# A change to a kernel

A Trainium2 kernel in raw Bass. Each change is traced through the code before it is run; then its result is given, and at the end why.

## The inputs

From the reference program:

~~~python
D_MODEL = 1024
BATCH = 1
SEQ = 1024
DEPTH = 1
D_MIX = D_MODEL
D_PLE = 256
DA = D_MIX // 2
HA = 4
DA_V = DA // HA
DA_QK = DA_V // 2
DB = D_MIX - DA
HB = 16
DB_H = DB // HB
D_IN = 3 * DA + 3 * DB
GRID_W = 64
WIN_R = 8
WIN_C = 16
Q_COLS = 16
K_COLS = 32
ROPE_THETA = 10000.0
EPS = 1e-6
Q_BLOCK = 128
NEG = -1e30
N_GROUPS = 4
EXPERTS_PER_GROUP = 8
N_EXPERTS = N_GROUPS * EXPERTS_PER_GROUP
TOP_K = 2
D_EXPERT = 512
MOE_BLOCK = 128
DEPTH_2 = 2
CHUNK = 64
D_MIX_2 = D_MODEL
D_RET = D_MIX_2 // 2
D_SB = D_MIX_2 - D_RET
RET_HEADS = 4
RET_HEAD_DIM = D_RET // RET_HEADS
SB_HEADS = 8
SB_HEAD_DIM = D_SB // SB_HEADS
ROPE_BASE = 10000.0
ADA_SCALE = 0.2
SPLIT_SIZES = [D_RET] * 4 + [D_SB] * 4
D_IN_2 = sum(SPLIT_SIZES)
_drawn_inputs = setup_inputs
def setup_inputs(seed=0):
    out = dict(first_inputs(seed))
    for name, value in second_inputs(seed + 1).items():
        if name != "x":
            out[name + "_2"] = value
    return out
def setup_inputs(seed=0):
    import zlib
    import numpy as np
    out = dict(_drawn_inputs(seed))
    spreads = {}
    factors = {'g_qa': 2.821,
     'g_ka': 2.707,
     'lam_q1': 2.734,
     'lam_k2': 6.045,
     'g_sub': 3.097,
     'g_qb': 8.0,
     'g_kb': 8.0,
     'rpb': 3.646,
     'g_ffn': 2.7,
     'g_plg': 8.0,
     'g_ple': 6.71,
     'norm_g_2': 8.0,
     'b_ada_2': 4.494,
     'final_g_2': 2.797}
    for name, (base, spread) in spreads.items():
        noise = np.random.default_rng([zlib.crc32(name.encode()), seed]).standard_normal(out[name].shape)
        drawn = base * np.exp(spread * noise) if base else spread * noise
        out[name] = __import__('jax').numpy.asarray(drawn.astype(out[name].dtype))
    for name, factor in factors.items():
        out[name] = (out[name] * factor).astype(out[name].dtype)
    return out
~~~

## The kernel

This version passes the check below. Parts that the changes do not touch are left out, as marked.

~~~python
import concourse.bass as bass
import numpy as np
from concourse import mybir
from contextlib import ExitStack
F = mybir.dt.float32
R = mybir.dt.float32r
BF = mybir.dt.bfloat16
I32 = mybir.dt.int32
ACT = mybir.ActivationFunctionType
ALU = mybir.AluOpType
X = mybir.AxisListType.X
P = 128
SEQ = 1024
DM = 1024
NT = SEQ // P
KT = DM // P
CH = 512
EPS = 1e-6
BIG = 1e30
class Scope:
    def __init__(self, nc, tag, stack):
        self.nc, self.tag, self.stack = nc, tag, stack
# ... lines 23 to 27 left out
    def sb(self, name, shape, dt=F):
        return self.stack.enter_context(self.nc.sbuf_tensor(f"{self.tag}_{name}", shape, dt))
    def sem(self, name):
        self.handles.append(self.nc.alloc_semaphore(name=f"{self.tag}_{name}"))
        return self.handles[-1]
    def pool_sem(self, name):
        return self.nc.alloc_semaphore(name=f"{self.tag}_{name}")
    def sems(self, name, n):
        return [self.sem(f"{name}{i}") for i in range(n)]
    def pool_sems(self, name, n):
        return [self.pool_sem(f"{name}{i}") for i in range(n)]
    def block(self):
        return self.stack.enter_context(self.nc.Block())
def row_to_all(row, n):
    return row.rearrange("(a n) -> a n", a=1).to_broadcast([P, n])
# ... lines 43 to 50 stand in the diff
    head = head and [head[o] for o in order]
    head_gain = {c: head_gain[o] for c, o in enumerate(order) if head_gain and o in head_gain}
    norm = gain is not None
# ... lines 54 to 64 left out
    with ExitStack() as stack:
        s = Scope(nc, tag, stack)
        x = k.x
        xh = s.sb("xh", [P, KT, SEQ], R)
        xl = s.sb("xl", [P, KT, SEQ], R)
# ... lines 70 to 76 stand in the diff
        raw_loaded, stored, extra_loaded = (s.sems(n, 2) for n in ("raw_loaded", "stored", "extra_loaded"))
        rows_loaded, consts_loaded = s.sem("rows_loaded"), s.sem("consts_loaded")
        early_loads = k.early_loads + (opening is not None)
        x_ss, x_ms, x_sd, x_rs, x_scaled, x_ready, x_turned, x_hi, x_lo = (s.sem(n) for n in (
            "x_ss", "x_ms", "x_sd", "x_rs", "x_scaled", "x_ready", "x_turned", "x_hi", "x_lo"))
        w_hi, w_lo, product, out_ready = (s.sem(n) for n in ("w_hi", "w_lo", "product", "out_ready"))
        t_hi, t_lo = s.sem("t_hi"), s.sem("t_lo")
        rows, consts = [], []
# ... lines 85 to 119 left out
                gate_b = s.sb("gate", [P, DM])
# ... lines 121 to 134 left out
        def _(sp):
# ... lines 136 to 141 left out
            for to, of in consts:
                sp.dma_start(to, of).then_inc(consts_loaded, 16)
            sp.dma_start(raw[1][:], w_v[:, :, columns(1)]).then_inc(raw_loaded[1], 16)
            def load_extra(c, t, p):
                rows = bass.ds(t * P, P)
                sp.dma_start(rt[p][:], resid[rows, columns(c)]).then_inc(extra_loaded[p], 16)
                if times is not None:
                    sp.dma_start(tt[p][:], times[rows, columns(c)]).then_inc(extra_loaded[p], 16)
            def tile(c, t, p, ahead):
                sp.wait_ge(out_ready, c * NT + t + 1)
                sp.dma_start(dst[bass.ds(t * P, P), columns(c)], out[p][:]).then_inc(stored[p], 16)
                if extras and ahead is not None:
                    load_extra(*ahead, p)
            def save(t):
                sp.wait_ge(f_ready, t + 1)
                sp.dma_start(final[1][t * P:(t + 1) * P, :], fx[t % FB][:]).then_inc(f_saved[t % FB], 16)
            if extras:
# ... lines 159 to 164 stand in the diff
                    sp.dma_start(raw[c % 2][:], w_v[:, :, columns(c + 2)]).then_inc(raw_loaded[c % 2], 16)
                elif c + 2 == C and after is not None:
                    sp.wait_ge(w_lo, KT * (C - 1) - DONE)
                    load_early(sp, k, *after)
# ... lines 169 to 183 left out
            for p in range(2):
                sp.wait_ge(stored[p], 16 * stored_chunks * NT // 2)
# ... lines 186 to 192 stand in the diff
                    pool.wait_ge(x_turned, 2 * j + p + 1)
                    pool.dma_start(x[p][:, 0:NK * P], src[bass.ds((2 * j + p + 2) * P, P), 0:NK * P]).then_inc(x_loaded[p], 16)
            if final is not None:
                pool.wait_ge(x_turned, NT)
                for t in range(NT):
                    pool.wait_ge(stored[t % 2], 16 * ((C - 1) * NT // 2 + t // 2 + 1))
                    if t >= FB:
                        pool.wait_ge(f_saved[t % FB], 16 * (t // FB))
                    pool.dma_start(fx[t % FB][:], dst[t * P:(t + 1) * P, :]).then_inc(f_loaded[t % FB], 16)
            if begin:
                pool.wait_ge(x_turned, NT)
                if norm:
                    pool.wait_ge(x_ready, NT)
                for to, row in zip(k.rows, begin):
                    pool.dma_start(to[:], row_to_all(row, DM)).then_inc(k.rows_begun, 16)
# ... lines 208 to 212 left out
        def _(act):
# ... lines 214 to 227 left out
            def take_turned(half):
                if turned is not None:
                    cols = slice(half * CH, (half + 1) * CH)
# ... lines 231 to 458 left out
        def _(pe):
            def turn(t):
# ... lines 461 to 468 stand in the diff
                    last = pe.transpose(psT[p][:, kt * P:(kt + 1) * P], x[p][:, kt * P:(kt + 1) * P], k.ident[:])
                last.then_inc(x_turned, 1)
# ... lines 471 to 514 left out
N_EXPERTS = N_GROUPS * PER_GROUP
# ... lines 516 to 520 left out
LAYERS = 2
D_PLE = 256
def router_phase(nc, k, src, gain, w_rg, w_re, consts, logit_fold, token_ids, p_src, w_ple, g_ple, ple, ahead_of_experts):
    NL = N_GROUPS + N_EXPERTS
    XB = NT
    KP = D_PLE // P
    rev, thresholds, block_no = consts[0:8], consts[8:8 + THRESHOLDS], consts[8 + THRESHOLDS:8 + THRESHOLDS + MAX_BLOCKS]
    with ExitStack() as stack:
# ... lines 529 to 533 left out
        HALF = P // 2
        w_group, w_expert, wr = s.sb("w_group", [P, KT, N_GROUPS]), s.sb("w_expert", [P, KT, N_EXPERTS]), s.sb("wr", [P, KT, HALF])
        halves, fold = [s.sb(f"halves{p}", [P, P]) for p in range(2)], s.sb("fold", [P, NL])
# ... lines 537 to 546 left out
        gmax, gsum, gate, kmax = (s.sb(n, [P, NT]) for n in ("gmax", "gsum", "gate", "kmax"))
# ... lines 548 to 557 left out
        blocks, upto, first = (s.sb(n, [P, N_EXPERTS]) for n in ("blocks", "upto", "first"))
# ... lines 559 to 575 left out
        x_loaded, x_stored = s.pool_sems("x_loaded", XB), s.pool_sems("x_stored", XB)
        gain_loaded, weights_loaded = s.sem("gain_loaded"), s.sem("weights_loaded")
        consts_loaded, cleared, spare_written = (s.sem(n) for n in ("consts_loaded", "cleared", "spare_written"))
        scattered, spare_h_written = s.pool_sem("scattered"), s.pool_sem("spare_h_written")
        x_ss, x_ms, x_sd, x_rs, x_ready, x_turned, x_out, logits = (s.sem(n) for n in (
            "x_ss", "x_ms", "x_sd", "x_rs", "x_ready", "x_turned", "x_out", "logits"))
# ... lines 582 to 852 left out
def expert_phase(nc, k, w1, w3, w2, h, after):
    HK = KT // 2
    YK = D_EXPERT // P
# ... lines 856 to 858 left out
    HM, YM = D_EXPERT // 4 * 3, DM // 4 * 3
    HQ, YQ = D_EXPERT // 4, DM // 4
    with ExitStack() as stack:
# ... lines 862 to 876 left out
        idx_loaded, row_loaded, gathered, stored = (s.pool_sem(n) for n in ("idx_loaded", "row_loaded", "gathered", "stored"))
        y_copied = s.sem("y_copied")
        h_used, y_used, x_turned, x_taken, silu_done, hid_ready, hid_turned, hid_taken, y_out = (s.sem(n) for n in (
            "h_used", "y_used", "x_turned", "x_taken", "silu_done", "hid_ready", "hid_turned", "hid_taken", "y_out"))
# ... lines 881 to 1019 left out
        def _(pe):
# ... lines 1021 to 1028 left out
            def up(n):
# ... lines 1030 to 1032 left out
                for j in range(4):
                    pe.wait_ge(h_loaded[j], 16 * (n + 1))
                    o = psH[j // 2]
                    for q in range(HK):
                        kt = (j % 2) * HK + q
                        first, end = kt == 0, kt == KT - 1
# ... lines 1039 to 1052 left out
            def down(n):
# ... lines 1054 to 1056 left out
                for j in range(2):
                    pe.wait_ge(y_loaded[j], 16 * (n + 1))
                    for i in range(HY):
                        q = j * HY + i
                        first, end = q == 0, q == YK - 1
                        for half in range(2):
                            cols = slice(0, CH) if half == 0 else slice(CH, YM)
# ... lines 1064 to 1077 left out
                down(n - 1)
                turn_hid(n)
# ... lines 1080 to 1086 stand in the diff
        qk_raw = [s.sb(f"raw{i}", [P, NT, DV]) for i in range(2)]
        v = [s.sb(f"v{b}", [P, NT, DV]) for b in range(2)]
        q_hi, q_lo, k_hi, k_lo = ([s.sb(f"{n}{b}", [P, SEQ], R) for b in range(2)] for n in ("q_hi", "q_lo", "k_hi", "k_lo"))
        TURN_AT = 2
# ... lines 1091 to 1107 left out
        consts_loaded, loaded = s.sem("consts_loaded"), s.sems("loaded", 3)
        turned, taken, lowered = s.sem("turned"), s.sem("taken"), s.sem("lowered")
# ... lines 1110 to 1112 left out
        did, dots_done, edots_done, ms_done, sd_done, final, stored = (s.sem(n) for n in (
# ... lines 1114 to 1116 left out
        rpb_sb = s.sb("rpb", [HB, OFFS * (2 * WIN_C - 1)])
        WB, GROUPS = 4, 4
        GP, SPAN = P // GROUPS, 3 * DM * LAYERS // HA
# ... lines 1120 to 1137 left out
        def _(sp):
# ... lines 1139 to 1142 left out
            def load(i, first):
                sp.dma_start((qk_raw[0], qk_raw[1], v[first[i] // DV % HA % 2])[i][:], proj[:, bass.ds(first[i], DV)].rearrange("(t p) d -> p t d", p=P)
                             ).then_inc(loaded[i], 16)
# ... lines 1146 to 1148 left out
            for to, row in list(zip(lam_b, lams)):
                sp.dma_start(to[:], row_to_all(row, DQK)).then_inc(consts_loaded, 16)
            sp.dma_start(gs[:], row_to_all(g_sub, DV)).then_inc(consts_loaded, 16)
# ... lines 1152 to 1154 left out
            for h in range(1, HA):
                first = [i * HA * DV + h * DV for i in range(3)]
                sp.wait_ge(turned, 4 * h)
# ... lines 1158 to 1163 left out
                    sp.wait_ge(pv_done, NT * (h - 1))
                load(2, first)
# ... lines 1166 to 1171 stand in the diff
            sp.wait_ge(stored, 16 * NT)
        @block.gpsimd
        def _(pool):
            lay_bias(pool, k, bias, rpb_sb, rpb, cleared, bias_laid)
            pool.memset(m_norm[:], 0.0).then_inc(norm_cleared, 1)
            pool.wait_ge(norm_cleared, 1)
            for g in range(GROUPS):
                part = slice(g * GP, (g + 1) * GP)
# ... lines 1180 to 1318 left out
        def _(dve):
# ... lines 1320 to 1354 left out
            def take_low(h, g):
                dve.wait_ge(taken, 4 * h + g + 1)
                cols = slice((g % 2) * CH, (g % 2 + 1) * CH)
# ... lines 1358 to 1395 left out
HB, DB_H, GRID, ROWS, WIN_R, WIN_C = 16, 32, 64, 16, 8, 16
OFFS = 2 * WIN_R - 1
PAIRS = HB // 2
QUADS = HB // 4
def lay_bias(pool, k, bias, rpb_sb, rpb, cleared, laid):
# ... lines 1401 to 1409 left out
    src = k.neg_rpb.rearrange("(p h) r w -> h p r w", h=2)
    def one(c, first, off):
        for h in range(2):
            pool.dma_start(k.bias_rows[bass.ds(c + h * GRID, 1), :, :, bass.ds(first, WIN_C)],
                           src[h:h + 1, :, :, bass.ds(off, WIN_C)]).then_inc(laid, 16)
    half = WIN_C // 2
    last = GRID - WIN_C
    with pool.Fori(0, half) as c:
        one(c, 0, WIN_C - 1 - c)
    with pool.Fori(half, last + half) as c:
        one(c, c - half, half - 1)
# ... lines 1421 to 1427 stand in the diff
        s = Scope(nc, "na", stack)
        STEPS, PIECES, TURN_AT = QUADS * ROWS, 8, 4
# ... lines 1430 to 1436 stand in the diff
        k_hi, k_lo = ([s.sb(f"{n}{i}", [P, SEQ], R) for i in range(2)] for n in ("k_hi", "k_lo"))
        sc = [[s.sb(f"sc{a}{b}", [P, CH]) for b in range(2)] for a in range(2)]
        e = [[s.sb(f"e{a}{b}", [P, CH]) for b in range(2)] for a in range(2)]
        eT = [s.sb(f"eT{b}", [P, CH]) for b in range(2)]
        spread = [s.sb(f"spread{a}", [P, QC]) for a in range(2)]
        inv_T = [s.sb(f"inv_T{a}", [P, GRID]) for a in range(2)]
# ... lines 1443 to 1456 stand in the diff
        multiplied, inverted, spread_done, factor_out, row_out = (s.sem(n) for n in (
            "multiplied", "inverted", "spread_done", "factor_out", "row_out"))
        block = s.block()
        def first_row(r):
# ... lines 1461 to 1468 stand in the diff
            def load_bias(q):
                sp.dma_start(bias[q % 2][:], k.bias_rows[:, 2 * q:2 * q + 2, :, :]).then_inc(bias_loaded[q % 2], 16)
            def load_v(q):
                own_v = slice(V0 + q * QC, V0 + (q + 1) * QC)
                sp.dma_start(v_even[q % 2][:], proj[:, own_v].rearrange("(t p) d -> p t d", p=P)).then_inc(v_loaded[q % 2], 16)
                sp.dma_start(v_odd[q % 2][:], proj[GRID:SEQ - GRID, own_v].rearrange("(t p) d -> p t d", p=P)
                             ).then_inc(v_loaded[q % 2], 16)
# ... lines 1476 to 1482 stand in the diff
                if q > 1:
                    sp.wait_ge(multiplied, ROWS * (q - 1))
# ... lines 1485 to 1490 stand in the diff
                pool.memset(part[:].bitcast(F), 0.0).then_inc(cleared, 1)
        @block.tensor
        def _(pe):
            def score(g):
# ... lines 1495 to 1498 left out
                if r == 0:
                    pe.wait_ge(lowered, PIECES * (q + 1))
                for i_pass, (qq, kk) in enumerate(((q_hi, k_hi), (q_lo, k_hi), (q_hi, k_lo))):
                    for b in range(2):
                        two = slice(b * 2 * DB_H, (b + 1) * 2 * DB_H)
                        last = pe.matmul(psS[b], qq[q % 2][two, r, 2 * b:2 * b + 2, :].rearrange("p h c -> p (h c)"),
                                         kk[q % 2][two, first_row(r) * GRID:first_row(r) * GRID + CH],
                                         start=(i_pass == 0), stop=(i_pass == 2))
# ... lines 1507 to 1520 stand in the diff
            score(1)
            for g in range(STEPS):
# ... lines 1523 to 1533 left out
                if r == 0:
                    pe.wait_ge(v_loaded[q % 2], 32 * (q // 2 + 1))
                pe.wait_ge(eT_ready, 2 * g + 2)
                for n in range(4):
                    row = first_row(r) + 2 * n
                    vv = (v_even if row % 2 == 0 else v_odd)[q % 2]
                    for h in range(4):
                        part = slice(h * DB_H, (h + 1) * DB_H)
# ... lines 1542 to 1548 left out
        def _(act):
            act.preload_act_table(ACT.Exp)
            def take_high(q, j):
# ... lines 1552 to 1558 left out
                for h in range(4):
                    part = slice(h * DB_H, (h + 1) * DB_H)
# ... lines 1561 to 1595 left out
        def _(dve):
# ... lines 1597 to 1625 left out
            def take_low(q, j):
                i, m = divmod(j, PIECES // 2)
                dve.wait_ge(taken, PIECES * q + j + 1)
                if i == 1:
                    cols = slice(m * PC, (m + 1) * PC)
                    dve.tensor_tensor(k_lo[q % 2][:, cols], psP[j % 2], k_hi[q % 2][:, cols].bitcast(F), ALU.subtract).then_inc(lowered, 1)
                    return
                for h in range(4):
                    part, rows = slice(h * DB_H, (h + 1) * DB_H), slice(m * PR, (m + 1) * PR)
                    last = dve.scalar_tensor_tensor(out=q_lo[q % 2][part, rows, h, :], in0=psP[j % 2][part, :].rearrange("p (r c) -> p r c", c=GRID),
                                                    scalar=-(DB_H ** -0.5), in1=q_hi[q % 2][part, rows, h, :].bitcast(F),
# ... lines 1637 to 1643 stand in the diff
            dve.wait_ge(bias_loaded[0], 16)
            dve.wait_ge(scored, 1)
# ... lines 1646 to 1650 left out
            for g in range(STEPS):
# ... lines 1652 to 1654 left out
                if g + 2 < STEPS:
                    dve.wait_ge(scored, g + 3)
                    if r == ROWS - 2:
                        dve.wait_ge(bias_loaded[(q + 1) % 2], 16 * ((q + 1) // 2 + 1))
# ... lines 1659 to 1663 left out
                    add_bias(g + 2)
                if q + 1 < QUADS and 0 <= r - TURN_AT - 1 < PIECES:
# ... lines 1666 to 1690 stand in the diff
            "stats_done", "moments_done", "ms_done", "rooted", "inverted", "shifted", "normed", "y_done"))
        PARTS = [(h, 0, NT) for h in range(HR - 1)] + [(HR - 1, 0, NT // 2), (HR - 1, NT // 2, NT)]
        block = s.block()
        def part(ap):
            return ap.rearrange("(t p) d -> p t d", p=P)
# ... lines 1696 to 1698 left out
        def _(sp):
            def load(h):
# ... lines 1701 to 1717 stand in the diff
            sp.wait_ge(stored, 16 * len(PARTS))
        @block.tensor
# ... lines 1720 to 1726 stand in the diff
                        for n in range(4):
                            last = pe.transpose(psT[b][:, n * P:(n + 1) * P], raw[h % 2][i][:, 4 * b + n, :], k.ident[:])
                        last.then_inc(turned, 1)
            def score(h):
# ... lines 1731 to 1738 left out
                if h == 0:
                    pe.wait_ge(v_loaded, 16)
# ... lines 1741 to 1768 left out
        def _(act):
            def take(h):
# ... lines 1771 to 1779 left out
                act.activation(kd[p][:], raw[p][1][:].rearrange("p t d -> p (t d)"), ACT.Copy, scale=k_dec[:, h:h + 1]).then_inc(kd_done, 1)
            def normalise(u, h, a, b):
# ... lines 1782 to 1787 left out
                for t in range(a, b):
                    last = act.activation(nrm[p][:, tile(t)], psX[p][:, tile(t)], ACT.Identity, scale=rs[p][:, t:t + 1],
# ... lines 1790 to 1796 stand in the diff
                if a == 0 and h + 2 < HR:
                    take(h + 2)
                normalise(u, h, a, b)
        @block.vector
        def _(dve):
            def decayed(h):
# ... lines 1803 to 1810 left out
                dve.tensor_tensor(tiles(qTd[p][:]), tiles(qT[p][:]), over_tiles(q_dec[:, h:h + 1, :], NT), ALU.mult).then_inc(qd_done, 1)
                for b in range(2):
                    cols = slice(b * CH, (b + 1) * CH)
# ... lines 1814 to 1842 left out
            def gated(u, h, a, b):
                p, ch = h % 2, slice(h * DR, (h + 1) * DR)
                dve.wait_ge(normed, u + 1)
# ... lines 1846 to 1852 stand in the diff
                moment(u, *part_)
                factors(u, *part_)
# ... lines 1855 to 1858 left out
                    gated(1, *PARTS[1])
                    decayed(3)
# ... lines 1861 to 1886 stand in the diff
            "hi0_done", "hi1_done", "lo_done", "summed", "carried", "weighed", "w_done", "product", "o_taken"))
        block = s_.block()
        def part(ap):
            return ap.rearrange("(t p) d -> p t d", p=P)
        def off(n):
            return max(P * UNITS[n][2] - CH * UNITS[n][1], 0)
        def cols(n):
            return slice(off(n), CH)
        def first(n):
# ... lines 1896 to 1902 left out
        def misc(n):
            pair, place = n // PER, n % PER
# ... lines 1905 to 1909 left out
        def wait_split_free(engine, n):
            if last(n):
                engine.wait_ge(summed, n + 1)
            else:
                engine.wait_ge(carried, carries_upto(n))
        @block.sync
        def _(sp):
            def load(pair):
# ... lines 1918 to 1930 stand in the diff
        @block.tensor
# ... lines 1932 to 1938 stand in the diff
            def score(n):
                pair, half, s = UNITS[n]
                p = pair % 2
                pe.wait_ge(lowered, 4 * (pair + 1))
# ... lines 1943 to 1967 left out
            def carry(n):
# ... lines 1969 to 1971 left out
                for i, part_ in enumerate((hi, lo)):
                    for a in range(2):
                        end = pe.matmul(psT[:, a, cols(n)], past_r[:], part_[n % 2][:, a, cols(n)], start=False, stop=(i == 1),
                                        skip_group_check=True)
                end.then_inc(carried, 1)
            def multiply(n):
# ... lines 1978 to 1984 stand in the diff
                    ch = (2 * pair + a) * DS
                    end = pe.matmul(psO[a * DS:(a + 1) * DS, cols(n)], v[:, s, ch:ch + DS], w[n % 2][:, a, cols(n)],
                                    start=first(n), stop=last(n), skip_group_check=True)
# ... lines 1988 to 2005 left out
        def _(act):
# ... lines 2007 to 2029 left out
            def high(n):
                if n < N:
# ... lines 2032 to 2034 left out
                    act.copy(hi[n % 2][:, 1, cols(n)], soft[n % 2][:, 1, cols(n)]).then_inc(hi1_done, 1)
            def weights(n):
                ap = w[n % 2][:, :, cols(n)]
                act.wait_ge(weighed, n + 1)
                act.activation(ap, ap, ACT.Exp).then_inc(w_done, 1)
            act.preload_act_table_set("natural_log_exp_and_others")
# ... lines 2041 to 2047 stand in the diff
            copy_z(0)
# ... lines 2049 to 2061 left out
        def _(dve):
            def lower(pair, group, bank):
# ... lines 2064 to 2067 left out
                to, of = ((k_lo, k_hi), (q_lo, q_hi))[group // 2]
# ... lines 2069 to 2095 left out
            def gate_o(i, n):
                pair, half = i // 2, 1 - i % 2
                dve.wait_ge(product, n + 1)
                own = k.gT[:, pair, half * CH:(half + 1) * CH]
# ... lines 2100 to 2120 left out
def build(nc, a, out):
    with ExitStack() as stack:
        k = Shared()
        k.ps = stack.enter_context(nc.psum_tensor("ps", [P, 8, CH], F))
        k.early, k.early_loads = stack.enter_context(nc.sbuf_tensor("early", [P, KT, CH], F)), 0
        k.early_loaded = stack.enter_context(nc.semaphore("early_loaded"))
        k.x = [stack.enter_context(nc.sbuf_tensor(f"x{p}", [P, DM], F)) for p in range(2)]
# ... lines 2128 to 2133 stand in the diff
        def scratch(name, shape, dt=F):
            return nc.dram_tensor(name, shape, dt).ap()
        k.tri_dram = a["triangle"]
# ... lines 2137 to 2140 left out
        proj, att, h3, h4, h5 = (scratch(n, [SEQ, w]) for n, w in (
            ("proj", 6 * CH), ("att", DM), ("h3", DM), ("h4", DM), ("h5", DM)))
        h1 = scratch("h1", [SEQ + P, DM])
        ple, proj2, y, mod = scratch("ple", [SEQ, DM]), scratch("proj2", [SEQ, 8 * CH]), scratch("y", [SEQ, DM]), scratch("mod", [LAYERS, 3, DM])
        x = a["x"][0]
        dense_phase(nc, k, "mix_in", x, a["w_in"][0], proj, ["normrope", "normrope", "copy", "norm", "norm", "copy"],
                    gain=a["g_mix"][0], rope=(a["cos_64"], a["sin_64"], DQK), head=[DQK, DQK, 0, DB_H, DB_H, 0],
# ... lines 2148 to 2158 stand in the diff
            for j in range(2):
                load_down(sp, k, a["w2"][0], slice(0, 1), j)
        experts = ExitStack()
        k.w_up = [experts.enter_context(nc.sbuf_tensor(f"w_up{j}", [P, KT // 2, CH], F)) for j in range(4)]
        k.w_down = [experts.enter_context(nc.sbuf_tensor(f"w_down{j}", [P, D_EXPERT // P // 2, DM], F)) for j in range(2)]
        k.up_loaded = [stack.enter_context(nc.semaphore(f"up_loaded{j}")) for j in range(4)]
        k.down_loaded = [stack.enter_context(nc.semaphore(f"down_loaded{j}")) for j in range(2)]
# ... lines 2166 to 2169 left out
        k.gT = stack.enter_context(nc.sbuf_tensor("gT", [P, HS * DS // P, SEQ], F))
        joint = ExitStack()
# ... lines 2172 to 2189 stand in the diff
def rope_table(dim):
    inv = (10000.0 ** (-np.arange(0, dim, 2, dtype=np.float32) / dim)).astype(np.float32)
    angle = (np.arange(SEQ, dtype=np.float32)[:, None] * inv[None, :]).astype(np.float32)
    return np.cos(angle), np.concatenate([-np.sin(angle), np.sin(angle)], axis=1)
def shape_constants():
# ... lines 2195 to 2202 left out
    c["neighbour"] = np.concatenate([(col % 64 // DB_H == p // GRID).astype(f), np.tile(np.eye(GRID, dtype=f), (2, 1))], axis=1)
# ... lines 2204 to 2210 left out
    decay = np.exp(np.abs(n[None, :] - n[:, None])[:, None, :] * log_gamma[None, :, None]) * allowed[:, None, :]
# ... lines 2212 to 2214 left out
    c["tile_decay"] = np.tile(np.exp(P * log_gamma), (P, 1)).astype(f)
# ... lines 2216 to 2231 left out
~~~

## The check

Each version is built for the chip and then run in the instruction-level simulator with its race detector on. The run must end, and the outputs must be finite and agree with the reference within bounds. A version can fail by a data race, a semaphore race, a deadlock, NaN or inf, wrong values, a read of memory that it has not written, or a refusal by the build. The simulator fills memory that was never written with NaN and refuses most reads of bytes that still belong to an earlier tile. The race detector takes semaphore waits and drains, with what follows from them, as order. Queue order serves between TensorE's matmuls and transposes, except in the row-tile case below; on another engine it does not order a compute instruction's write after an earlier compute instruction's read, whatever the distance. It also counts as data races, when nothing orders them, two engines on one PSUM bank and 32-partition quadrant, reads included; two matmuls from different row tiles of one tiling mode into one bank and quadrant; and two Pool instructions in which different Q7 cores both read or both write the same 16 partitions, the cores being counted from each operand's start partition. A wait on an engine's compute instruction covers its earlier compute instructions. Most reads of SBUF or PSUM bytes last written under another tensor's name are refused, padding included.

## Change 1, to the kernel above

~~~diff
--- before.py
+++ after.py
@@ -43,8 +43,28 @@
 def load_early(engine, k, w, first):
     engine.dma_start(k.early[:], w[:, first * CH:(first + 1) * CH].rearrange("(k p) n -> p k n", p=P)).then_inc(k.early_loaded, 16)
     k.early_loads += 1
+def load_rows_ahead(engine, k, src, cols):
+    for p in range(2):
+        engine.dma_start(k.x[p][:, 0:cols], src[p * P:(p + 1) * P, 0:cols]).then_inc(k.rows_ahead[p], 16)
+    k.ahead_loads += 1
+def load_retention_first(sp, k, proj, decay, q_decay, k_decay, tile_decay):
+    RET = HR * DR
+    for i in range(2):
+        sp.dma_start(k.ret_raw[i], proj[:, i * RET:i * RET + DR].rearrange("(t p) d -> p t d", p=P)).then_inc(k.ret_loaded[i], 16)
+    sp.dma_start(k.ret_dec, decay).then_inc(k.ret_consts_loaded, 16)
+    sp.dma_start(k.ret_k_dec, k_decay).then_inc(k.ret_consts_loaded, 16)
+    sp.dma_start(k.ret_t_dec, tile_decay).then_inc(k.ret_consts_loaded, 16)
+    sp.dma_start(k.ret_q_dec.rearrange("p h n -> p (h n)"), row_to_all(q_decay, HR * P)).then_inc(k.ret_consts_loaded, 16)
+def load_stick_first(sp, k, proj, consts):
+    S0, SB = 4 * HR * DR, HS * DS
+    for i in (1, 0):
+        sp.dma_start(k.stick_raw[i][:], proj[:, S0 + i * SB:S0 + i * SB + 2 * DS].rearrange("(t p) d -> p t d", p=P)).then_inc(k.stick_loaded[i], 16)
+    for i, of in enumerate(consts):
+        sp.dma_start(k.stick_con[:, i, :], of).then_inc(k.stick_con_loaded, 16)
+    sp.dma_start(k.stick_v[:], proj[:, S0 + 2 * SB:S0 + 3 * SB].rearrange("(t p) d -> p t d", p=P)).then_inc(k.stick_v_loaded, 16)
 def dense_phase(nc, k, tag, src, w, dst, kinds, gain=None, shift=None, rope=None, head=None,
-                head_gain=None, resid=None, gate=None, times=None, order=None, after=None, turned=None, begun=False, begin=None, final=None, opening=None):
+                head_gain=None, resid=None, gate=None, times=None, order=None, after=None, turned=None, begun=False, begin=None, final=None, opening=None,
+                rows_ahead=False, prepare=None):
     C = len(kinds)
     order = order or list(range(C))
     kinds = [kinds[o] for o in order]
@@ -70,7 +90,7 @@
         raw = [k.early, s.sb("raw", [P, KT, CH])]
         wh, wl = k.w_split if begun or begin else [s.sb(n, [P, 2, KT, CH], R) for n in ("wh", "wl")]
         SPLITS, DONE = C + 1 if begin else C, KT if begun else 0
-        begun_loads = k.begun_loads
+        begun_loads, ahead_loads = k.begun_loads, k.ahead_loads
         out = [s.sb(f"out{p}", [P, CH]) for p in range(2)]
         psT = [k.ps[:, b:b + 2, :].rearrange("p b n -> p (b n)") for b in (0, 4)]
         x_loaded = s.pool_sems("x_loaded", 2)
@@ -159,6 +179,12 @@
                 for p in range(2):
                     load_extra(0, p, p)
             for c in range(stored_chunks):
+                if prepare is not None and c == prepare[0]:
+                    sp.wait_ge(x_ready, NT)
+                    sp.wait_ge(x_turned, NT)
+                    for p in range(2):
+                        sp.wait_ge(stored[p], 16 * (c - 1) * NT // 2)
+                    prepare[1](sp)
                 if c + 2 < C:
                     if KT * (c + 1) > DONE:
                         sp.wait_ge(w_lo, KT * (c + 1) - DONE)
@@ -186,7 +212,7 @@
         @block.gpsimd
         def _(pool):
             for p in range(2):
-                if not begun:
+                if not begun and not rows_ahead:
                     pool.dma_start(x[p][:, 0:NK * P], src[p * P:(p + 1) * P, 0:NK * P]).then_inc(x_loaded[p], 16)
             with pool.Fori(0, NT // 2 - 1) as j:
                 for p in range(2):
@@ -461,8 +487,10 @@
                 p = t % 2
                 if norm:
                     pe.wait_ge(x_ready, t + 1)
+                elif rows_ahead and t < 2:
+                    pe.wait_ge(k.rows_ahead[p], 16 * ahead_loads)
                 else:
-                    pe.wait_ge(x_loaded[p], 16 * (t // 2 + 1))
+                    pe.wait_ge(x_loaded[p], 16 * (t // 2 + 1 - rows_ahead))
                 if t >= 2:
                     pe.wait_ge(x_lo, t - 1)
                 for kt in range(NK):
@@ -1080,7 +1108,7 @@
             down(N2 + 1)
 HA, DQK, DV = 4, 64, 128
 LAM_INIT = 0.8 - 0.6
-def diff_attention_phase(nc, k, proj, dst, lams, g_sub, rpb, c, w_ada, b_ada, norm_g, mod):
+def diff_attention_phase(nc, k, proj, dst, lams, g_sub, rpb, c, w_ada, b_ada, norm_g, mod, neighbour):
     TILES = HA * NT
     with ExitStack() as stack:
         s = Scope(nc, "da", stack)
@@ -1166,6 +1194,11 @@
             for i in range(KT * (HA - 1) + WB, KT * HA):
                 sp.wait_ge(ada_used, i - WB + 1)
                 load_ada(i)
+            sp.dma_start(k.na_own[:], neighbour[:, 0:4 * DB_H]).then_inc(k.na_consts_loaded, 16)
+            sp.dma_start(k.na_fold[:], neighbour[:, 4 * DB_H:4 * DB_H + GRID]).then_inc(k.na_consts_loaded, 16)
+            for i in range(2):
+                first = (3 + i) * CH
+                sp.dma_start(k.na_raw[i][:], proj[:, first:first + 4 * DB_H].rearrange("(t p) d -> p t d", p=P)).then_inc(k.na_loaded[i], 16)
             for t in range(NT):
                 sp.wait_ge(final, HA * (t + 1))
                 sp.dma_start(dst[t * P:(t + 1) * P, 0:HA * DV], o_all[:, t, :]).then_inc(stored, 16)
@@ -1421,7 +1454,7 @@
     with pool.Fori(last + half, GRID) as c:
         one(c, last, last - c + WIN_C - 1)
     pool.wait_ge(laid, 16 * (2 * GRID + 3))
-def neighbourhood_phase(nc, k, proj, consts, after):
+def neighbourhood_phase(nc, k, proj, att, after):
     Q0, K0, V0 = 3 * 512, 4 * 512, 5 * 512
     QC = 4 * DB_H
     with ExitStack() as stack:
@@ -1430,7 +1463,7 @@
         PC = SEQ * 2 // PIECES
         PR = PC // GRID
         bias = [s.sb(f"bias{i}", [P, 2, OFFS, GRID]) for i in range(2)]
-        raw = [s.sb(f"raw{i}", [P, NT, QC]) for i in range(2)]
+        raw, own, fold = k.na_raw, k.na_own, k.na_fold
         v_even = [s.sb(f"v_even{i}", [P, NT, QC]) for i in range(2)]
         v_odd = [s.sb(f"v_odd{i}", [P, NT - 1, QC]) for i in range(2)]
         q_hi, q_lo = ([s.sb(f"{n}{i}", [P, ROWS, 4, GRID], R) for i in range(2)] for n in ("q_hi", "q_lo"))
@@ -1443,14 +1476,12 @@
         neg_max = [[s.sb(f"neg_max{a}{b}", [P, 1]) for b in range(2)] for a in range(2)]
         total = [s.sb(f"total{a}", [P, 2]) for a in range(2)]
         inv = [s.sb(f"inv{a}", [P, 2]) for a in range(2)]
-        own = s.sb("own", [P, QC])
-        fold = s.sb("fold", [P, GRID])
         spare = s.sb("spare", [P, 3])
         psS = [k.ps[:, b, :] for b in range(2)]
         psT = [k.ps[:, 4 + b, :] for b in range(2)]
         psO, psR = ([k.ps[:, 6 + a, i * GRID:(i + 1) * GRID] for a in range(2)] for i in range(2))
         psP = [k.ps[:, 2 + a, 0:PC] for a in range(2)]
-        consts_loaded, loaded, v_loaded, bias_loaded = s.sem("consts_loaded"), s.sems("loaded", 2), s.sems("v_loaded", 2), s.sems("bias_loaded", 2)
+        loaded, v_loaded, bias_loaded = s.sems("loaded", 2), s.sems("v_loaded", 2), s.sems("bias_loaded", 2)
         spared, lowered, low_cleared = s.sem("spared"), s.sem("lowered"), s.sem("low_cleared")
         cleared, turned, taken = (s.sem(n) for n in ("cleared", "turned", "taken"))
         scored, biased, exped, e_turned, eT_ready = (s.sem(n) for n in ("scored", "biased", "exped", "e_turned", "eT_ready"))
@@ -1461,8 +1492,6 @@
             return min(max(r - WIN_R // 2, 0), ROWS - WIN_R)
         @block.sync
         def _(sp):
-            sp.dma_start(own[:], consts[:, 0:QC]).then_inc(consts_loaded, 16)
-            sp.dma_start(fold[:], consts[:, QC:QC + GRID]).then_inc(consts_loaded, 16)
             def load_qk(first):
                 for i in range(2):
                     sp.dma_start(raw[i][:], proj[:, bass.ds(first[i], QC)].rearrange("(t p) d -> p t d", p=P)).then_inc(loaded[i], 16)
@@ -1476,7 +1505,7 @@
             for q in range(QUADS):
                 if q > 0:
                     sp.wait_ge(turned, PIECES * q)
-                load_qk([Q0 + q * QC, K0 + q * QC])
+                    load_qk([Q0 + q * QC, K0 + q * QC])
                 if q > 1:
                     sp.wait_ge(biased, 2 * ROWS * (q - 1))
                 load_bias(q)
@@ -1485,6 +1514,8 @@
                 load_v(q)
                 if q == 1:
                     load_early(sp, k, *after)
+            sp.wait_ge(turned, PIECES * QUADS)
+            load_rows_ahead(sp, k, att, DM - QUADS * P)
         @block.gpsimd
         def _(pool):
             for part in (q_hi[0], q_hi[1], q_lo[1]):
@@ -1507,14 +1538,16 @@
                 last.then_inc(scored, 1)
             def turn(q, j):
                 i, m = divmod(j, PIECES // 2)
-                if m == 0:
-                    pe.wait_ge(loaded[i], 16 * (q + 1))
+                if m == 0 and isinstance(q, int) and q == 0:
+                    pe.wait_ge(k.na_loaded[i], 16)
+                elif m == 0:
+                    pe.wait_ge(loaded[i], 16 * q)
                 if PIECES * q + j > 1:
                     pe.wait_ge(lowered, PIECES * q + j - 1)
                 for n in range(2):
                     last = pe.transpose(psP[j % 2][:, n * P:(n + 1) * P], raw[i][:, 2 * m + n, :], k.ident[:])
                 last.then_inc(turned, 1)
-            pe.wait_ge(consts_loaded, 32)
+            pe.wait_ge(k.na_consts_loaded, 32)
             for j in range(PIECES):
                 turn(0, j)
             score(0)
@@ -1637,7 +1670,7 @@
                                                     op0=ALU.mult, op1=ALU.subtract)
                 last.then_inc(lowered, 1)
             dve.memset(q_lo[0][:].bitcast(F), 0.0).then_inc(low_cleared, 1)
-            dve.wait_ge(consts_loaded, 32)
+            dve.wait_ge(k.na_consts_loaded, 32)
             dve.wait_ge(low_cleared, 1)
             for j in range(PIECES):
                 take_low(0, j)
@@ -1666,25 +1699,23 @@
                     take_low(q + 1, r - TURN_AT - 1)
             out_of(STEPS - 1)
 HR, DR = 4, 128
-def retention_phase(nc, k, tag, proj, dst, decay, q_decay, k_decay, tile_decay):
+def retention_phase(nc, k, tag, layer, proj, dst, stick_consts):
     RET = HR * DR
     with ExitStack() as stack:
         s = Scope(nc, tag, stack)
-        raw = [[s.sb(f"raw{i}{p}", [P, NT, DR]) for i in range(2)] for p in range(2)]
+        raw = [k.ret_raw, [s.sb(f"raw{i}", [P, NT, DR]) for i in range(2)]]
         v, g = s.sb("v", [P, NT, RET]), s.sb("g", [P, NT, RET])
         qT, kT, kd, nrm = ([s.sb(f"{n}{p}", [P, SEQ]) for p in range(2)] for n in ("qT", "kT", "kd", "nrm"))
         qTd, sm, state = ([s.sb(f"{n}{p}", [P, SEQ]) for p in range(2)] for n in ("qTd", "sm", "state"))
         stats, moments = ([s.sb(f"{n}{p}", [P, NT, w]) for p in range(2)] for n, w in (("stats", 6), ("moments", 2)))
         ms, sd, rs, shift = ([s.sb(f"{n}{p}", [P, NT]) for p in range(2)] for n in ("ms", "sd", "rs", "shift"))
         y = s.sb("y", [P, NT, RET])
-        dec = s.sb("dec", [P, HR, P])
-        q_dec = s.sb("q_dec", [P, HR, P])
-        k_dec, t_dec = s.sb("k_dec", [P, HR]), s.sb("t_dec", [P, HR])
+        dec, q_dec, k_dec, t_dec = k.ret_dec, k.ret_q_dec, k.ret_k_dec, k.ret_t_dec
         psT = [k.ps[:, i, :] for i in range(2)]
         psKV = k.ps[:, 4:6, :].rearrange("p b n -> p (b n)")
         psX = [k.ps[:, b:b + 2, :].rearrange("p b n -> p (b n)") for b in (2, 6)]
         loaded = [s.sems(f"loaded{p}", 2) for p in range(2)]
-        v_loaded, g_loaded, consts_loaded, stored = (s.sem(n) for n in ("v_loaded", "g_loaded", "consts_loaded", "stored"))
+        v_loaded, g_loaded, stored = (s.sem(n) for n in ("v_loaded", "g_loaded", "stored"))
         turned, taken, kd_done, scored, kv_done, qd_done, sm_done, state_done, product = (s.sem(n) for n in (
             "turned", "taken", "kd_done", "scored", "kv_done", "qd_done", "sm_done", "state_done", "product"))
         stats_done, moments_done, ms_done, rooted, inverted, shifted, normed, y_done = (s.sem(n) for n in (
@@ -1701,17 +1732,13 @@
                 for i in range(2):
                     first = h * DR + i * RET
                     sp.dma_start(raw[h % 2][i][:], part(proj[:, first:first + DR])).then_inc(loaded[h % 2][i], 16)
-            load(0)
-            sp.dma_start(dec[:], decay).then_inc(consts_loaded, 16)
-            sp.dma_start(k_dec[:], k_decay).then_inc(consts_loaded, 16)
-            sp.dma_start(t_dec[:], tile_decay).then_inc(consts_loaded, 16)
-            sp.dma_start(q_dec[:].rearrange("p h n -> p (h n)"), row_to_all(q_decay, HR * P)).then_inc(consts_loaded, 16)
             sp.dma_start(v[:], part(proj[:, 2 * RET:3 * RET])).then_inc(v_loaded, 16)
             load(1)
             sp.dma_start(g[:], part(proj[:, 3 * RET:4 * RET])).then_inc(g_loaded, 16)
             for h in range(HR - 2):
                 sp.wait_ge(kd_done, h + 1)
                 load(h + 2)
+            load_stick_first(sp, k, proj, stick_consts)
             for u, (h, a, b) in enumerate(PARTS):
                 sp.wait_ge(y_done, u + 1)
                 sp.dma_start(part(dst[:, h * DR:(h + 1) * DR])[:, a:b, :], y[:, a:b, h * DR:(h + 1) * DR]).then_inc(stored, 16)
@@ -1720,7 +1747,10 @@
         def _(pe):
             def turn(h):
                 for i in range(2):
-                    pe.wait_ge(loaded[h % 2][i], 16 * (h // 2 + 1))
+                    if h == 0:
+                        pe.wait_ge(k.ret_loaded[i], 16 * (layer + 1))
+                    else:
+                        pe.wait_ge(loaded[h % 2][i], 16 * ((h + 1) // 2))
                     for b in range(2):
                         if 4 * h + 2 * i + b >= 2:
                             pe.wait_ge(taken, 4 * h + 2 * i + b - 1)
@@ -1790,7 +1820,7 @@
                                           bias=shift[p][:, t:t + 1])
                 last.then_inc(normed, 1)
             act.preload_act_table(ACT.Sqrt)
-            act.wait_ge(consts_loaded, 16 * 4)
+            act.wait_ge(k.ret_consts_loaded, 64 * (layer + 1))
             take(0)
             take(1)
             for u, (h, a, b) in enumerate(PARTS):
@@ -1846,7 +1876,7 @@
                 if h == 0:
                     dve.wait_ge(g_loaded, 16)
                 dve.tensor_tensor(y[:, a:b, ch], nrm[p][:, a * P:b * P].rearrange("p (t d) -> p t d", d=DR), g[:, a:b, ch], ALU.mult).then_inc(y_done, 1)
-            dve.wait_ge(consts_loaded, 16 * 4)
+            dve.wait_ge(k.ret_consts_loaded, 64 * (layer + 1))
             decayed(0)
             decayed(1)
             for u, part_ in enumerate(PARTS):
@@ -1861,26 +1891,24 @@
             gated(len(PARTS) - 1, *PARTS[-1])
 HS, DS = 8, 64
 Z_TOP = 40.0
-def stick_breaking_phase(nc, k, tag, proj, consts, after):
+def stick_breaking_phase(nc, k, tag, layer, proj, y, after):
     S0, SB = 4 * HR * DR, HS * DS
     UNITS = [(pair, half, s) for pair in range(HS // 2) for half in (1, 0) for s in range(4 * half + 3, -1, -1)]
     N = len(UNITS)
     PER = N // (HS // 2)
     with ExitStack() as stack:
         s_ = Scope(nc, tag, stack)
-        raw = [s_.sb(f"raw{i}", [P, NT, 2 * DS]) for i in range(2)]
-        v = s_.sb("v", [P, NT, SB])
+        raw, v, con = k.stick_raw, k.stick_v, k.stick_con
         q_hi, q_lo, k_hi, k_lo = ([s_.sb(f"{n}{p}", [P, SEQ], R) for p in range(2)] for n in ("q_hi", "q_lo", "k_hi", "k_lo"))
         z = [s_.sb(f"z{p}", [P, 2, CH]) for p in range(3)]
         soft, w = ([s_.sb(f"{n}{p}", [P, 2, CH]) for p in range(2)] for n in ("soft", "w"))
         hi, lo = ([s_.sb(f"{n}{p}", [P, 2, CH], R) for p in range(2)] for n in ("hi", "lo"))
-        con = s_.sb("con", [P, 3, P])
         mask_r, upto_r, past_r, ident_r = (s_.sb(n, [P, P], R) for n in ("mask_r", "upto_r", "past_r", "ident_r"))
         psZ = [k.ps[:, 2 * p:2 * p + 2, :] for p in range(2)]
         psT = k.ps[:, 4:6, :]
         psO = k.ps[:, 6, :]
         psM = k.ps[:, 7, :]
-        loaded, v_loaded, con_loaded = s_.sems("loaded", 2), s_.sem("v_loaded"), s_.sem("con_loaded")
+        loaded = s_.sems("loaded", 2)
         con_done, turned, taken, lowered, scored, copied, capped, exped, logged, softed = (s_.sem(n) for n in (
             "con_done", "turned", "taken", "lowered", "scored", "copied", "capped", "exped", "logged", "softed"))
         hi0_done, hi1_done, lo_done, summed, carried, weighed, w_done, product, o_taken = (s_.sem(n) for n in (
@@ -1918,13 +1946,10 @@
                 for i in (1, 0):
                     first_col = S0 + i * SB + pair * 2 * DS
                     sp.dma_start(raw[i][:], part(proj[:, first_col:first_col + 2 * DS])).then_inc(loaded[i], 16)
-            load(0)
-            for i, of in enumerate(consts):
-                sp.dma_start(con[:, i, :], of).then_inc(con_loaded, 16)
-            sp.dma_start(v[:], part(proj[:, S0 + 2 * SB:S0 + 3 * SB])).then_inc(v_loaded, 16)
             sp.wait_ge(turned, 4)
             load(1)
             load_early(sp, k, *after)
+            load_rows_ahead(sp, k, y, DM - SB)
             for pair in range(2, HS // 2):
                 sp.wait_ge(turned, 4 * pair)
                 load(pair)
@@ -1932,7 +1957,10 @@
         def _(pe):
             def turn(pair, group, bank):
                 i, b = (1 - group // 2), 1 - group % 2
-                pe.wait_ge(loaded[i], 16 * (pair + 1))
+                if pair == 0:
+                    pe.wait_ge(k.stick_loaded[i], 16 * (layer + 1))
+                else:
+                    pe.wait_ge(loaded[i], 16 * pair)
                 for t in range(4):
                     end = pe.transpose(bank[:, t * P:(t + 1) * P], raw[i][:, 4 * b + t, :], k.ident[:])
                 end.then_inc(turned, 1)
@@ -1978,7 +2006,7 @@
                 pair, half, s = UNITS[n]
                 pe.wait_ge(w_done, n + 1)
                 if n == 0:
-                    pe.wait_ge(v_loaded, 16)
+                    pe.wait_ge(k.stick_v_loaded, 16 * (layer + 1))
                 if first(n) and n > 0:
                     pe.wait_ge(o_taken, halves_before(n))
                 for a in range(2):
@@ -2041,7 +2069,7 @@
             for group in range(4):
                 take(0, group, psZ[group // 2][:, group % 2, :])
                 if group == 1:
-                    act.wait_ge(con_loaded, 48)
+                    act.wait_ge(k.stick_con_loaded, 48 * (layer + 1))
                     for i, to in enumerate((mask_r, upto_r, past_r)):
                         act.copy(to[:], con[:, i, :]).then_inc(con_done, 1)
                     act.copy(ident_r[:], k.ident[:]).then_inc(con_done, 1)
@@ -2128,6 +2156,16 @@
         k.rows = [stack.enter_context(nc.sbuf_tensor(f"rows{p}", [P, DM], F)) for p in range(2)]
         k.x_begun = [stack.enter_context(nc.semaphore(f"x_begun{p}")) for p in range(2)]
         k.rows_begun, k.begun_loads = stack.enter_context(nc.semaphore("rows_begun")), 0
+        k.rows_ahead, k.ahead_loads = [stack.enter_context(nc.semaphore(f"rows_ahead{p}")) for p in range(2)], 0
+        k.na_loaded, k.ret_loaded, k.stick_loaded = ([stack.enter_context(nc.semaphore(f"{n}{i}")) for i in range(2)] for n in (
+            "na_first_loaded", "ret_first_loaded", "stick_first_loaded"))
+        k.na_consts_loaded, k.ret_consts_loaded, k.stick_con_loaded, k.stick_v_loaded = (stack.enter_context(nc.semaphore(n)) for n in (
+            "na_consts_loaded", "ret_consts_loaded", "stick_con_loaded", "stick_v_loaded"))
+        k.na_raw = [k.x[i][:].rearrange("p (t d) -> p t d", t=NT) for i in range(2)]
+        k.na_own, k.na_fold = k.rows[0][:, 0:4 * DB_H], k.rows[0][:, 4 * DB_H:4 * DB_H + GRID]
+        k.ret_raw = [k.x[i][:].rearrange("p (t d) -> p t d", d=DR) for i in range(2)]
+        k.ret_dec, k.ret_q_dec = (k.rows[0][:, i * HR * P:(i + 1) * HR * P].rearrange("p (h n) -> p h n", n=P) for i in range(2))
+        k.ret_k_dec, k.ret_t_dec = (k.rows[1][:, i * HR:(i + 1) * HR] for i in range(2))
         k.ident = stack.enter_context(nc.sbuf_tensor("ident", [P, P], F))
         k.block_expert = stack.enter_context(nc.sbuf_tensor("block_expert", [P, MAX_BLOCKS + 2], I32))
         k.ident_loaded = stack.enter_context(nc.semaphore("ident_loaded"))
@@ -2148,11 +2186,11 @@
                     head_gain={0: a["g_qa"][0], 1: a["g_ka"][0], 3: a["g_qb"][0], 4: a["g_kb"][0]},
                     order=[2, 0, 1, 3, 4, 5], opening=(a["ident"], (a["w_in"][0], 2)))
         diff_attention_phase(nc, k, proj, att, [a[n][0] for n in ("lam_q1", "lam_k1", "lam_q2", "lam_k2")],
-                             a["g_sub"][0], a["rpb"][0], a["c_2"][0], a["w_ada_2"], a["b_ada_2"], a["norm_g_2"], mod)
+                             a["g_sub"][0], a["rpb"][0], a["c_2"][0], a["w_ada_2"], a["b_ada_2"], a["norm_g_2"], mod, a["neighbour"])
         with ExitStack() as mixer:
             k.att_T = mixer.enter_context(nc.sbuf_tensor("att_T", [P, QUADS, SEQ], F))
-            neighbourhood_phase(nc, k, proj, a["neighbour"], after=(a["w_out"][0], 0))
-            dense_phase(nc, k, "mix_out", att, a["w_out"][0], h1, ["resid"] * 2, resid=x, turned=k.att_T)
+            neighbourhood_phase(nc, k, proj, att, after=(a["w_out"][0], 0))
+            dense_phase(nc, k, "mix_out", att, a["w_out"][0], h1, ["resid"] * 2, resid=x, turned=k.att_T, rows_ahead=True)
         def first_expert(sp):
             for j in range(4):
                 load_up(sp, k, a["w1"][0], a["w3"][0], slice(0, 1), j)
@@ -2172,18 +2210,23 @@
         k.w_split = [joint.enter_context(nc.sbuf_tensor(n, [P, 2, KT, CH], R)) for n in ("wh", "wl")]
         dense_phase(nc, k, "ple_gate", h1, a["w_plg"][0], h3, ["gated"] * 2, gain=a["g_plg"][0], resid=h1, times=ple,
                     after=(a["w_in_2"][0], 2), begin=(mod[0, 1], mod[0, 0]))
+        def retention_first(sp):
+            load_retention_first(sp, k, proj2, a["decay"], a["q_decay"], a["k_decay"], a["tile_decay"])
         for l, (h_in, h_out) in enumerate(((h3, h4), (h4, h5))):
             dense_phase(nc, k, f"in{l}", h_in, a["w_in_2"][l], proj2,
                         ["rope", "rope", "copy", "silu", "copy", "copy", "copy", "silu_T"],
                         gain=mod[l, 1], shift=mod[l, 0], rope=(a["cos_128"], a["sin_128"], DR),
-                        order=[2, 0, 1, 4, 5, 6, 3, 7], begun=True)
+                        order=[2, 0, 1, 4, 5, 6, 3, 7], begun=True, prepare=(4, retention_first))
             joint.close()
-            retention_phase(nc, k, f"ret{l}", proj2, y, a["decay"], a["q_decay"], a["k_decay"], a["tile_decay"])
-            stick_breaking_phase(nc, k, f"stick{l}", proj2, (a["stick_mask"], a["stick_upto"], a["triangle"]),
-                                 after=(a["w_out_2"][l], 0))
+            with ExitStack() as pair:
+                k.stick_raw = [pair.enter_context(nc.sbuf_tensor(f"stick{l}_raw{i}", [P, NT, 2 * DS], F)) for i in range(2)]
+                k.stick_v = pair.enter_context(nc.sbuf_tensor(f"stick{l}_v", [P, NT, HS * DS], F))
+                k.stick_con = pair.enter_context(nc.sbuf_tensor(f"stick{l}_con", [P, 3, P], F))
+                retention_phase(nc, k, f"ret{l}", l, proj2, y, (a["stick_mask"], a["stick_upto"], a["triangle"]))
+                stick_breaking_phase(nc, k, f"stick{l}", l, proj2, y, after=(a["w_out_2"][l], 0))
             if l + 1 < LAYERS:
                 k.w_split = [joint.enter_context(nc.sbuf_tensor(f"{n}_{l}", [P, 2, KT, CH], R)) for n in ("wh", "wl")]
-            dense_phase(nc, k, f"out{l}", y, a["w_out_2"][l], h_out, ["resid"] * 2, resid=h_in, gate=mod[l, 2], turned=k.gT,
+            dense_phase(nc, k, f"out{l}", y, a["w_out_2"][l], h_out, ["resid"] * 2, resid=h_in, gate=mod[l, 2], turned=k.gT, rows_ahead=True,
                         after=(a["w_in_2"][l + 1], 2) if l + 1 < LAYERS else None,
                         begin=(mod[l + 1, 1], mod[l + 1, 0]) if l + 1 < LAYERS else None,
                         final=(a["final_g_2"], out[0]) if l + 1 == LAYERS else None)
~~~

### Trace

1. Hunks in order.
- Helpers: `load_rows_ahead` fills `k.x[0..1]`; `load_retention_first` fills views of `k.x` and `k.rows`; `load_stick_first` fills `k.stick_*`. `dense_phase` gains `rows_ahead` and `prepare`.
- Dense SP loop: at `c == prepare[0]`, four waits and the prepare call. Pool skips its first two x loads; PE `turn` waits `k.rows_ahead`.
- Diff attention SP: loads `k.na_own`, `k.na_fold` (in `k.rows[0]`) and `k.na_raw` (in `k.x`).
- Neighbourhood: raw/own/fold become those views, `load_qk` only for q>0, waits renumbered, att rows loaded into `k.x` at the end.
- Retention: raw[0] and constants become views, `load(0)` goes, stick loads are added.
- Stick: raw, v, con come from outside; waits change; y rows are loaded ahead.
- Build: new semaphores, views, an ExitStack `pair`, new call arguments.

2. Names and shapes. `k.na_raw` splits 1024 columns into 8 × 128, `k.ret_raw` likewise. `k.ret_dec` is columns 0:512 of `k.rows[0]`, `k.ret_q_dec` 512:1024; `k_dec` and `t_dec` are 0:4 and 4:8 of `k.rows[1]`. `na_own` is 0:128, `na_fold` 128:192. No overlap inside any one use. The views belong to tensors x0, x1, rows0, rows1, and writes and reads go through those same names, so the rule on another tensor's bytes is not touched. Does `stick0_raw0` clash with the Scope's `stick0` tag? The phase no longer allocates raw, v or con. `na_consts_loaded` likewise replaces the Scope's removed semaphore of that name. Both clear.

3. Neighbourhood loads. Diff attention reads `proj` from column (3+i)*512 = 1536 and 2048, which are Q0 and K0, so the q=0 data are the same as before. For q=0 PE waits `k.na_loaded[i]` 16, one DMA each. For q=1 it waits `loaded[i]` 16*1, met by the first `load_qk`; q=3 waits 48, the third. Before each reload SP waits `turned` 8*q, which every transpose of the previous quad must reach. Constants: two DMAs of 16 against waits of 32 on PE and DVE, so both must land. The printed lines of diff attention use no `k.x` or `k.rows`; its left-out lines cannot be checked, though its visible buffers are its own.

4. Rows ahead into mix_out. SP waits `turned` 8*4 = 32, the last transpose, before overwriting `k.x`; PE waited for the last `loaded` before those transposes, so both the read and the earlier DMA write are ordered. The source is att columns 0:1024-512 = 512, written by diff attention, whose SP ends on `stored` 16*8. `k.ahead_loads` is 1 when mix_out is built, and captured: waits are 16. For out0 it is 2 (32), for out1 3 (48); each semaphore gets one DMA per use, so the full count names exactly that DMA.

5. Dense loop with `rows_ahead`. Pool j=0, p=0 waits `x_turned` 1, then writes x[0] with tile 2; PE at t=2 waits `x_loaded[0]` 16*(1+1-1) = 16. At t=7: 16*(3+1-1) = 48, the third load of p=1 (j=2). Each load follows the transpose of its slot, which followed the ahead DMA. The width 512 equals what `turn` reads if NK is 4; NK's line is left out, but 512 is the part outside `turned`'s four 128-row slabs in both att_T and gT. No underfilled column appears.

6. `prepare` at c=4. Is it possibly too early for columns 0 and 1? The order is [2,0,1,4,...], so those columns are positions 1 and 2, and the wait is 16*3*8//2 = 192 on each parity: 12 stores, four per chunk, exactly positions 0 to 2. Can chunk 3's stores fill the count? SP issues a store only after `out_ready`, and out[p] has one buffer per parity; the producer's wait on `stored` before rewriting it is in left-out lines, yet any safe reuse requires it, so at most one store per parity is in flight. Sixteen stores per parity have been issued by then; count 192 cannot stand for a missing one of the first twelve.

7. Overwriting x and rows there. Last readers of `k.x` are the transposes: `x_turned` 8 covers them. Readers of `k.rows` are the gain and shift steps; PE waits `x_ready` t+1 before transposing the normalised tile, so `x_ready` 8 must come after both. The old Pool code also waits `x_turned` and `x_ready` before loading `k.rows`, which matches that reading. Does SP stall for ever? Chunk 0 already needs all eight tiles turned, and chunks 0 to 3 have `out_ready`; nothing waits on the prepared data in this phase. No cycle. Those DMAs then finish during the phase or are waited for by retention through persistent semaphores.

8. Retention counts. h=0 waits `k.ret_loaded[i]` 16*(layer+1). h=1: `loaded[1]` 16*(2//2) = 16, from `load(1)`. h=2: `loaded[0]` 16*(3//2) = 16, from `load(2)`, now the first on that semaphore. h=3: 16*2 = 32. Constants: four DMAs of 16 per layer against 64*(layer+1). `load(2)` still waits `kd_done` 1, and kd reads raw[0][1] after the taken transposes. `k.ret_k_dec` is [P,4], sliced [:, h:h+1] as a [P,1] scale: legal. The new views that ACT, DVE and PE read are all SBUF.

9. Stick loads. `load_stick_first` runs in retention's SP with no wait: its targets are freshly allocated in `pair`, disjoint from the phase's buffers, and no earlier user remains after the in phase's block. Its proj2 columns 2048, 2560 and 3072:3584 were stored in the previous phase, which ends on the `stored` total. Every byte of raw, v and the three con slices is written. Waits: 16*(layer+1), 48*(layer+1), 16*(layer+1); pair 1 waits `loaded` 16, pair 3 waits 48. `load(1)` follows `turned` 4, so raw is free.

10. Rows ahead in stick. `k.x` was last read by retention's raw[0] uses, in a closed block; stick's raw does not live there. `k.x` stays untouched until out{l} turns it. In out0, the later begin loads follow `x_turned` 8.

11. Space in retention. Phase: raw 8 KiB, v and g 32, four pairs 32, three pairs 24, y 16, small ones under 1; about 113 KiB. `pair`: 8 + 16 + 1.5 = 25.5. Held globals visible: early 16, x 8, rows 8, gT 16, ident 0.5, block_expert 0.2. About 187 KiB against roughly 208 usable by the Trainium skill's SBUF page; w_split was closed by `joint.close()`. Stick's own peak is unchanged. Allocation nests: `pair` closes before `joint` reopens.

12. Semaphore reuse over layers. Layer 1's increments on the `k` semaphores come phases after layer 0's waits, separated by blocks, and the targets grow with the layer. Twelve persistent semaphores are added while several scoped ones go; the full count cannot be formed from the printed lines, so the semaphore limit is not tested here.

13. Weighing. No step ended in a fault. The riskiest new access is `prepare`'s overwrite of `k.x` and `k.rows` while in{l} still runs, closed by `sp.wait_ge(x_ready, NT)` with `sp.wait_ge(x_turned, NT)`; its proj2 read is closed by the 192 count. What remains open is hidden lines of diff attention and the semaphore total. The forecast is that the version passes.

Verdict before the run: it passes the check (chance of passing: 86 in 100).

### Result

The version passed the check. It also gave the right result on a Trainium2 chip.

## Why change 1 passed

A near version failed with a data race:

~~~text
RaceCondition: Single-core race (core 0)
WRITE(x0) without proper synchronization with prior op WRITE(x0) that updates na_loaded0 to 16, but this WRITE only waited on na_loaded0 >= 0 since its last clear or decrement (112 increments before that are not counted). Both are SDMA packets (numbered per (queue, engine) ring, over the whole run, in the order their producers registered them): prior is packets on HWDGE queue of SP (qSPDynamicHW) engines 0,1,2,3,4,5,6,7,8,9,10,11,12,13,14,15 (#127 on engine 0); current is packets on HWDGE queue of SP (qSPDynamicHW) engines 0,1,2,3,4,5,6,7,8,9,10,11,12,13,14,15 (#133 on engine 0): same ring (en [cut]
[cut]
~~~

From that version to this one:

~~~diff
--- before.py
+++ after.py
@@ -1515,5 +1515,6 @@
                 if q == 1:
                     load_early(sp, k, *after)
-                    load_rows_ahead(sp, k, att, DM - QUADS * P)
+            sp.wait_ge(turned, PIECES * QUADS)
+            load_rows_ahead(sp, k, att, DM - QUADS * P)
         @block.gpsimd
         def _(pool):
~~~

The easiest break is `load_rows_ahead` in the neighbourhood phase. `k.x[0]` and `k.x[1]` serve as `k.na_raw` for all four quads, so att rows may land only after the last quad is transposed. `sp.wait_ge(turned, PIECES * QUADS)`, 32, ensures that: PE reaches its last transposes only after `loaded[i]` 48, so both the DMA writes and the reads of `x` are behind it.

The near version issued the rows under `if q == 1:`. Its last wait on `turned` was 8, before `load_qk` refilled `k.x` for quad 1. The message's `na_loaded0` is the scope's `loaded0` (`k.na_loaded[0]` is named `na_first_loaded0`), at 16 after quad 1's load. In issue order after it come `raw[1]`, bias, `v_even`, `v_odd`, early and the row load: six later, which fits #127 and #133. SP had not waited for that load.

The rule is in the message, and in the Trainium skill's DMA page: a DMA's write is not ordered after an earlier DMA's write, even through the same engine, without a wait on the completion semaphore. On a chip the two writes could mix, and the loads for quads 2 and 3 would overwrite the rows as well (not run).

The trace in hindsight. The forecast was right. Step 4 decided it: it quotes `turned` 8*4 = 32 before the overwrite and adds that PE waited for the last `loaded`, which orders the earlier DMA write too: the same kind of pair as in the message, where the earlier write is quad 1's load. Step 13 ranked `prepare` as riskier; the near failure lay at step 4's place. Recounted: `loaded` 16, 32, 48; `stored` 192; twelve new semaphores; about 187 KiB. Steps 5, 6 and 7 rest partly on left-out lines (NK, the reuse wait on `out`, the readers of `k.rows`); steps 3 and 12 left hidden lines and the semaphore total open. The pass settles those for the build and the simulator, and the run on a chip gave the right result.

To carry over. When a prefetch reuses a buffer that a loop keeps refilling by DMA, check that the issuing engine has waited past the last refill and its last reader, not just the current trip's earlier reader; issue order on one DMA queue does not order two writes.
